# A change to a kernel

A Trainium2 kernel in Tile. Each change is traced through the code before it is run; then its result is given, and at the end why.

## The inputs

From the reference program:

~~~python
D_MODEL = 1024
BATCH = 1
SEQ = 2048
DEPTH = 1
DEC_BATCH = 8
DEC_SEQ = 16
PAST_LEN = 128
CHUNK = 64
GDN_HEADS = 4
GDN_HEAD_DIM = 128
GDN_WIDTH = GDN_HEADS * GDN_HEAD_DIM
SC_WIDTH = D_MODEL - GDN_WIDTH
GDN_CONV = 4
SC_CONV = 3
D_FF = -(-8 * D_MODEL // (3 * 256)) * 256
EPS = 1e-6
OFF_QKV = 3 * GDN_WIDTH
OFF_Z = OFF_QKV + GDN_WIDTH
OFF_B = OFF_Z + GDN_HEADS
OFF_A = OFF_B + GDN_HEADS
OFF_SB = OFF_A + SC_WIDTH
OFF_SC = OFF_SB + SC_WIDTH
IN_DIM = OFF_SC + SC_WIDTH
kernel_name = 'hybrid_gdn_shortconv_stream_step'
_drawn_inputs = setup_inputs
def setup_inputs(seed: int = 0) -> dict:
    key = jax.random.key(seed)
    ks = jax.random.split(key, 24)
    f32 = jnp.float32
    def nrm(k, shape, scale):
        return jax.random.normal(k, shape, f32) * scale
    def gain(k, shape):
        return 1.0 + 0.02 * jax.random.normal(k, shape, f32)
    dt = jnp.exp(jax.random.uniform(ks[9], (DEPTH, GDN_HEADS), f32, np.log(1e-3), np.log(1e-1)))
    return {
        'x_prompt': nrm(ks[0], (BATCH, SEQ, D_MODEL), 1.0),
        'x_sample': nrm(ks[1], (DEC_BATCH, DEC_SEQ, D_MODEL), 1.0),
        'cache_gdn_conv': nrm(ks[2], (DEPTH, DEC_BATCH, GDN_CONV - 1, 3 * GDN_WIDTH), 1.0),
        'state_gdn': nrm(ks[3], (DEPTH, DEC_BATCH, GDN_HEADS, GDN_HEAD_DIM, GDN_HEAD_DIM), 0.05),
        'cache_sc_conv': nrm(ks[4], (DEPTH, DEC_BATCH, SC_CONV - 1, SC_WIDTH), 1.0),
        'norm_mix_pre': gain(ks[5], (DEPTH, D_MODEL)),
        'w_in': nrm(ks[6], (DEPTH, D_MODEL, IN_DIM), D_MODEL ** -0.5),
        'conv_qkv_w': nrm(ks[7], (DEPTH, GDN_CONV, 3 * GDN_WIDTH), GDN_CONV ** -0.5),
        'a_log': jnp.log(jax.random.uniform(ks[8], (DEPTH, GDN_HEADS), f32, 1.0, 16.0)),
        'dt_bias': dt + jnp.log(-jnp.expm1(-dt)),
        'gdn_norm_w': gain(ks[10], (DEPTH, GDN_HEAD_DIM)),
        'conv_sc_w': nrm(ks[11], (DEPTH, SC_CONV, SC_WIDTH), SC_CONV ** -0.5),
        'w_o': nrm(ks[12], (DEPTH, D_MODEL, D_MODEL), D_MODEL ** -0.5),
        'norm_mix_post': gain(ks[13], (DEPTH, D_MODEL)),
        'norm_ffn_pre': gain(ks[14], (DEPTH, D_MODEL)),
        'w_gate': nrm(ks[15], (DEPTH, D_MODEL, D_FF), D_MODEL ** -0.5),
        'w_up': nrm(ks[16], (DEPTH, D_MODEL, D_FF), D_MODEL ** -0.5),
        'w_down': nrm(ks[17], (DEPTH, D_FF, D_MODEL), D_FF ** -0.5),
        'norm_ffn_post': gain(ks[18], (DEPTH, D_MODEL)),
    }
def setup_inputs(seed=0):
    import zlib
    import numpy as np
    out = dict(_drawn_inputs(seed))
    spreads = {}
    factors = {'gdn_norm_w': 5.744, 'norm_mix_post': 3.327, 'norm_ffn_pre': 3.429, 'norm_ffn_post': 5.037}
    for name, (base, spread) in spreads.items():
        noise = np.random.default_rng([zlib.crc32(name.encode()), seed]).standard_normal(out[name].shape)
        drawn = base * np.exp(spread * noise) if base else spread * noise
        out[name] = __import__('jax').numpy.asarray(drawn.astype(out[name].dtype))
    for name, factor in factors.items():
        out[name] = (out[name] * factor).astype(out[name].dtype)
    return out
~~~

## The kernel

This version passes the check below. Parts that the changes do not touch are left out, as marked.

~~~python
from contextlib import ExitStack
import numpy as np
import concourse.bass as bass
import concourse.tile as tile
from concourse import mybir
from concourse._compat import with_exitstack
F32 = mybir.dt.float32
F32R = mybir.dt.float32r
BF16 = mybir.dt.bfloat16
AF = mybir.ActivationFunctionType
ALU = mybir.AluOpType
PSUM = bass.MemoryType.PSUM
DRAM = bass.MemoryType.DRAM
P = 128
D = 1024
KD = D // P
H = 4
DFF = 2816
NF = DFF // P
NT = 17
SAMPLE = 16
NS = 8
LS = 16
EPS = 1e-6
NEG = -1.0e30
GROUPS = [[0, 1, 2, 3], [4, 5, 6, 7], [8, 9, 10], [11, 12, 16], [13, 14, 15]]
PLACE = {t: (gi, i) for gi, g in enumerate(GROUPS) for i, t in enumerate(g)}
MAXT = max(len(g) for g in GROUPS)
W1 = MAXT * P
WF = max(W1, 2 * P + NS * (LS + 3))
RAWG = -1
# ... lines 32 to 40 stand in the diff
TLS = True
O_SPLIT = 7
NPD, NPT, NPG = 3, 2, 2
NR, NKV, NACC = 3, 2, 3
XKB = 4
NHX = 2
NWB = 12
NDA = 6
NDR = 4
NWE = 4
NSP = 2
NDQ = 12
NDW = 21
FGROUPS = [list(range(0, 6)), list(range(6, 12)), list(range(12, 17))]
FPLACE = {t: (gi, i) for gi, g in enumerate(FGROUPS) for i, t in enumerate(g)}
FCHUNKS = [range(0, 4), range(4, 8), range(8, 12), range(12, 16), range(16, 22)]
FCH = {f: (ch, kk) for ch, c in enumerate(FCHUNKS) for kk, f in enumerate(c)}
# ... lines 58 to 60 left out
def shape_constants():
# ... lines 62 to 66 left out
    same = (i[:, None] // LS) == (i[None, :] // LS)
# ... lines 68 to 71 left out
    c[:, 640:648] = (i[:, None] // LS) == np.arange(NS)[None, :]
# ... lines 73 to 76 left out
def kernel_body(
    ctx: ExitStack,
# ... lines 79 to 99 left out
):
    nc = tc.nc
    V, A, G, T = nc.vector, nc.scalar, nc.gpsimd, nc.tensor
# ... lines 103 to 105 left out
    mixs = [dram.tile([P, 4, len(g) * P], F32, name=f"mixs{gi}") for gi, g in enumerate(GROUPS)]
    wsplit = [dram.tile([P, 2, KD, P], F32, name=f"wsplit{j}") for j in range(28)]
    hTd = [dram.tile([P, KD, len(g) * P], F32, name=f"hTd{gi}") for gi, g in enumerate(FGROUPS)]
    partd = [[dram.tile([len(g) // 2, P, 7, len(c) // 2, P], F32, name=f"partd{gi}_{ch}") for ch, c in enumerate(FCHUNKS)]
             for gi, g in enumerate(FGROUPS)]
    lastd = [dram.tile([P, 2, len(c) // 2, P], F32, name=f"lastd{ch}") for ch, c in enumerate(FCHUNKS)]
# ... lines 112 to 124 left out
    def rstd(small, ss, n, scale, eps, tag):
        m = small.tile([P, n], F32, tag=tag[0] + "m", name=tag + "m")
        V.tensor_scalar(out=m, in0=ss, scalar1=scale, scalar2=eps, op0=ALU.mult, op1=ALU.add)
        r = small.tile([P, n], F32, tag=tag + "r", name=tag + "r")
        G.tensor_tensor(out=r, in0=m, in1=neghalf[:, :n], op=ALU.pow)
        return r
    def mm3(ps, pairs):
        n = len(pairs)
        for i, (l, r) in enumerate(pairs):
            T.matmul(ps, l, r, start=(i == 0), stop=(i == n - 1))
    ps_o, ps_a = ExitStack(), ExitStack()
    ps_p = ctx.enter_context(ExitStack())
    with ExitStack() as ph:
# ... lines 138 to 141 left out
        small = ph.enter_context(tc.tile_pool(name="small", bufs=2))
# ... lines 143 to 158 left out
        mark = {}
        early_w, early_m, last_stores = [], [], []
        inner = ph.enter_context(ExitStack())
        psg = inner.enter_context(tc.tile_pool(name="psg", bufs=NPG, space=PSUM))
        pso = inner.enter_context(tc.tile_pool(name="pso", bufs=8 - NPD - NPT - NPG, space=PSUM))
        hp = inner.enter_context(tc.tile_pool(name="hp", bufs=KD + NHX))
        wp = inner.enter_context(tc.tile_pool(name="wp", bufs=2))
        cp = inner.enter_context(tc.tile_pool(name="cp", bufs=2))
        h4 = lambda a: a.rearrange("p (h d) -> p h d", h=H)
        sl = lambda a: a.rearrange("p (s l) -> p s l", s=NS)
        def bc(a):
            return a.unsqueeze(2).broadcast_to([P, H, P])
        def xbuf():
            return cp.tile([P, W1], F32, tag="xk", name="xk", bufs=XKB)
        def diagonal(r, n):
            rg = xbuf()
            V.tensor_mul(rg[:, :n * P].rearrange("p (t i) -> p t i", t=n), ident.unsqueeze(1).broadcast_to([P, n, P]),
                         r.unsqueeze(2).broadcast_to([P, n, P]))
            return rg
        def spread(rg, n):
            c = n * P
            ps = tbank()
            T.matmul(ps[:, :c], ones, rg[:, :c], start=True, stop=True)
            rb = small.tile([P, W1], F32, tag="rb", name="rb")
            A.copy(rb[:, :c], ps[:, :c])
            return rb
        def split(xk, k, c, hi, lo):
            h = hp.tile([P, W1], F32R, tag="hi", name="hi")
            l = hp.tile([P, W1], F32R, tag="lo", name="lo")
            mark["hi"] = A.activation(h[:, :c], xk[:, :c], AF.Copy, scale=g_pre[:, k:k + 1])
            V.scalar_tensor_tensor(l[:, :c], xk[:, :c], g_pre[:, k:k + 1],
                                   h[:, :c].bitcast(F32), op0=ALU.mult, op1=ALU.subtract)
            hi.append(h)
            lo.append(l)
        def x_rows_load(tiles, i, nx):
            if not i:
                nx["ss"] = small.tile([P, 2 * MAXT], F32, tag="xss", name="xss")
                nx["hi"], nx["lo"], nx["xk"] = [], [], []
            nx["xt"] = []
            for q in range(2):
                xt = cp.tile([P, W1], F32, tag="x", name="xt")
                with tc.issue_after(wloads[-1].ins):
                    nc.sync.dma_start(out=xt, in_=x[tiles[i], :, q * 512:(q + 1) * 512])
                nx["xt"].append(xt)
        def x_rows(i, nx):
            for q, xt in enumerate(nx["xt"]):
                acc = nx["ss"][:, q * MAXT + i:q * MAXT + i + 1]
                with tc.issue_after(mark["A"].ins):
                    A.activation(xt, xt, AF.Square, accum_out=acc)
        def x_factors(tiles, nx):
# ... lines 209 to 211 left out
            nx["rg"] = diagonal(rstd(small, ss[:, :n], n, 1.0 / D, EPS, "x"), n)
        def x_spread(tiles, nx):
            nx["rb"] = spread(nx["rg"], len(tiles))
        def x_load(tiles, k, nx):
            c, (gi, _) = len(tiles) * P, PLACE[tiles[0]]
            xk = xbuf() if k < KD - 2 else cp.tile([P, W1], F32, tag="x", name="xt")
            o = sum(len(g) for g in GROUPS[:gi]) * P
            with tc.issue_after(wloads[-1].ins):
                nc.sync.dma_start(out=xk[:, :c], in_=xT[k, :, o:o + c])
            nx["xk"].append(xk)
        def x_norm(tiles, k, nx):
            c, xk = len(tiles) * P, nx["xk"][k]
            with tc.issue_after(mark["V"].ins):
                V.tensor_mul(xk[:, :c], xk[:, :c], nx["rb"][:, :c])
        def x_split(tiles, k, nx):
            split(nx["xk"][k], k, len(tiles) * P, nx["hi"], nx["lo"])
        wloads = []
        stores = []
        def weights(j, gi):
            w2 = wp.tile([P, 2, KD, P], F32R, tag="w2", name="w2", bufs=3)
            wh, wl = w2[:, 0], w2[:, 1]
            late = j % 4 == 3
            if not (gi <= late or (gi == RAWG and j % 2)):
                wloads.append(nc.sync.dma_start(out=w2.bitcast(F32), in_=wsplit[j]))
                while stores:
                    stores.pop()()
                return wh, wl
            wr = wp.tile([P, KD, P], F32, tag="wr", name="wr", bufs=2)
            parts = 1 if wloads else 2
            for q in range(parts):
                c = slice(KD // parts * q, KD // parts * (q + 1))
                wload = nc.sync.dma_start(out=wr[:, c], in_=w_in[j, :, c])
                mark["cast"] = A.copy(wh[:, c], wr[:, c])
                mark["rest"] = V.tensor_tensor(out=wl[:, c], in0=wr[:, c], in1=wh[:, c].bitcast(F32), op=ALU.subtract)
            wloads.append(wload)
            while stores and len(wloads) > 3:
                stores.pop(0)()
# ... lines 249 to 255 stand in the diff
                j, gi = order.pop(0)
                pending.append((j, *weights(j, gi)))
        def matmuls(ps, w, hi, lo, c, ks):
            wh, wl = w
            for k in ks:
                for l, r in ((wh, hi), (wh, lo), (wl, hi)):
                    T.matmul(ps[:, :c], l[:, k, :], r[k][:, :c], start=(k == 0 and r is hi and l is wh), stop=(k == KD - 1 and l is wl))
        def taps(acc, raw, w, n):
            for d in range(n - 1):
                r = V.scalar_tensor_tensor(acc, raw(d), w[:, d:d + 1], acc, op0=ALU.mult, op1=ALU.add)
            return r
        def evacuate(out, src, rb, a, b):
            if rb is None:
# ... lines 269 to 274 stand in the diff
            n = len(tiles)
            npr = sum(t != SAMPLE for t in tiles)
            c, pc = n * P, npr * P
            w = cw[:, ci, :]
            acc = cp.tile([P, WF], F32, tag="acc", name="acc", bufs=NACC)
            R = cp.tile([P, 3 + WF], F32, tag="R", name="R", bufs=NR)
            f = pc
            G.tensor_copy(R[:, 0:3], hist[:, ci, :])
            evacuate(R[:, 3:3 + pc], ps[:, :pc], rb, 0, pc)
            G.tensor_copy(hist[:, ci, :], R[:, pc:pc + 3])
            if npr < n:
                f = pc + NS * (3 + LS)
                Rs = segments(R, pc, 3, 3 + LS)
                V.tensor_copy(Rs[:, :, 0:3], cch[:, ci])
# ... lines 289 to 301 stand in the diff
                T.transpose(ps[:, i * P:(i + 1) * P], src[:, i * P:(i + 1) * P], ident)
            return ps, ps[:, :n * P].rearrange("p (t d) -> p t d", d=P)
        def sumsq(ps, n, ss, h):
            sq = cp.tile([P, W1], F32, tag="cs", name="sq")
            A.activation(sq[:, :n * P], ps[:, :n * P], AF.Square)
            V.tensor_reduce(out=ss[:, :4 * n].rearrange("p (t h) -> p h t", h=H)[:, h], in_=sq[:, :n * P].rearrange("p (t d) -> p t d", d=P),
                            axis=AX.X, op=ALU.add)
        def sm(nm, w=4 * MAXT):
            return small.tile([P, w], F32, tag=nm, name=nm)
        def finish_block(j, ps, g):
            tiles, n, rb = g["tiles"], g["n"], g["rb"]
            c = n * P
            pc = g["npr"] * P
            kind, h = BLOCKS[j]
            if kind == "k":
                o = gp.tile([P, W1], F32, tag="kT", name="kT", bufs=H)
                conv_qkv(tiles, 4 + h, ps, o, rb)
                g["kT"].append(o)
                def later():
                    tb, t3 = turned(o, n)
                    sumsq(tb, n, g["ssk"], h)
                    A.copy(g["kt"][:, h, :n], t3)
                return later
            if kind == "q":
                o = gp.tile([P, W1], F32, tag="qT", name="qT", bufs=H)
                conv_qkv(tiles, h, ps, o, rb)
                g["qT"].append(o)
                def later():
                    tb, _ = turned(o, n)
                    sumsq(tb, n, g["ssq"], h)
                return later
            if kind == "v":
                raw = cp.tile([P, W1], F32, tag="vraw", name="vraw", bufs=NKV)
                conv_qkv(tiles, 8 + h, ps, raw, rb)
                def later():
                    _, t3 = turned(raw, n)
                    for i in range(n):
                        A.activation(g["vt"][:, h, i], t3[:, i], AF.Copy, scale=g["rt"][:, 4 * i + h:4 * i + h + 1])
                return later
            if kind == "z":
                src = ps[:, :c]
                if rb is not None:
# ... lines 344 to 355 stand in the diff
                cs = g["cs"]
                g["acc"] = acc = cp.tile([P, WF], F32, tag="acc", name="acc", bufs=NACC)
                u = cp.tile([P, 3 + WF], F32, tag="R", name="u", bufs=NR)
                f = pc
                G.tensor_copy(u[:, 0:2], shist[:, h, :])
                V.tensor_mul(u[:, 2:2 + pc], cs[:, :pc], ps[:, :pc])
                G.tensor_copy(shist[:, h, :], u[:, pc:pc + 2])
                if pc < c:
                    f = pc + NS * (2 + LS)
                    us = segments(u, pc, 2, 2 + LS)
                    V.tensor_copy(us[:, :, 0:2], sch[:, h])
                    V.tensor_mul(us[:, :, 2:], v(cs), v(ps))
                    V.tensor_copy(sch[:, h], us[:, :, LS:LS + 2])
                mark["A"] = A.activation(acc[:, :f], u[:, 2:2 + f], AF.Copy, scale=w[:, 2:3])
                mark["V"] = taps(acc[:, :f], lambda d: u[:, d:d + f], w, 3)
            if kind == "B":
                acc = g["acc"]
                last = h == 3 and g["gi"] + 1 == len(GROUPS)
                yo = wk.tile([P, W1], F32, tag="ye", name="yo") if last else cp.tile([P, W1], F32, tag="cs", name="yo")
                V.tensor_mul(yo[:, :pc], acc[:, :pc], ps[:, :pc])
                if pc < c:
                    V.tensor_mul(v(yo), segments(acc, pc, 0, 2 + LS)[:, :, 2:], v(ps))
                if rb is not None:
                    V.tensor_mul(yo[:, :c], yo[:, :c], rb[:, :c])
                if last:
                    last_stores.append((mixs[g["gi"]][:, h, :], yo[:, :c]))
                else:
                    nc.scalar.dma_start(out=mixs[g["gi"]][:, h, :], in_=yo[:, :c])
        def gate_matmuls(hi, lo, n, ks=range(KD), ps=None):
            ps = ps or bank()
            for k in ks:
                for v in (hi, lo):
                    T.matmul(ps[:16, :n * P], wba[:, k, :], v[k][:, :n * P], start=(k == 0 and v is hi), stop=(k == KD - 1 and v is lo))
            return ps
        def gate_products(g, ps=None):
            n, c = g["n"], g["n"] * P
            ps = ps or gate_matmuls(g["hi"], g["lo"], n)
            bsb = xbuf()[:16]
            src = ps[:16, :c]
            if g["rb"] is not None:
                src = bsb[:, :c]
                V.tensor_mul(src, ps[:16, :c], g["rb"][:16, :c])
            A.activation(bsb[:, :c], src, AF.Identity, scale=gsct[:, 0:1], bias=gbia[:, 0:1])
            g["bsb"] = bsb
        def gate_rates(g):
            n, bsb = g["n"], g["bsb"]
            ps = bank()
            for i in range(n):
                T.transpose(ps[:, i * 16:(i + 1) * 16], bsb[:, i * P:(i + 1) * P], ident[:16, :16])
# ... lines 405 to 413 left out
            A.activation(e[:, :m], ab[:, :m], AF.Exp, scale=-1.0)
# ... lines 415 to 426 left out
        def gate_sums(g):
# ... lines 428 to 430 left out
            q = 4 * g["npr"]
            T.matmul(ps[:, 0:q], tri_p, gg[:, 0:q], start=True, stop=True)
            T.matmul(ps[:, 64:64 + q], ones, gg[:, 0:q], start=True, stop=True)
            if g["npr"] < n:
                T.matmul(ps[:, q:q + 4], tri_s, gg[:, q:q + 4], start=True, stop=True)
                T.matmul(ps[:, 64 + q:64 + q + 4], blk_s, gg[:, q:q + 4], start=True, stop=True)
# ... lines 437 to 440 left out
                T.matmul(ps[:, 128:128 + 4 * NS], ones, gs, start=True, stop=True)
# ... lines 442 to 444 left out
            with tc.issue_after(A.activation(tl[:, :m], tl[:, :m], AF.Exp).ins):
                A.activation(eG[:, :m], ps[:, :m], AF.Exp)
                A.activation(eL[:, :m], ps[:, 64:64 + m], AF.Exp)
                if g["npr"] < n:
# ... lines 449 to 451 left out
                A.activation(sb[:, :m].rearrange("p (t h) -> p t h", h=H), g["sp3"][:, :n, 0:4], AF.Exp, scale=-1.0)
# ... lines 453 to 455 left out
        def gate_decay(g):
# ... lines 457 to 459 left out
            T.transpose(ps[:m, :P], nG[:, :m], ident)
            rw = small.tile([4 * MAXT, P], F32, tag="rw", name="rw", bufs=1)
            V.tensor_scalar_mul(rw[:m], ps[:m, :P], -1.0)
            grow = dram.tile([4 * MAXT, P], F32, name=f"grow{g['gi']}")
# ... lines 464 to 466 left out
        def decay_mask(g, i):
            dt, nG, t = g["dt"], g["nG"], g["tiles"][i]
            with tc.issue_after(mark["V"].ins):
# ... lines 470 to 477 left out
        def key_norms(g):
# ... lines 479 to 481 left out
            G.tensor_tensor(out=rt[:, :m], in0=ssk[:, :m], in1=half[:, :m], op=ALU.pow)
# ... lines 483 to 486 left out
        def pair_keys(g, i):
            c = slice(i * P, (i + 1) * P)
            ps = bank()
            for h in range(H):
                T.matmul(ps[:, h * P:(h + 1) * P], g["kT"][h][:, c], g["kT"][h][:, c], start=True, stop=True)
            V.tensor_mul(AU[:, i], h4(ps), g["dt"][:, i])
        def pair_queries(g, i):
            c = slice(i * P, (i + 1) * P)
            ps = bank()
            for h in range(H):
                T.matmul(ps[:, h * P:(h + 1) * P], g["kT"][h][:, c], g["qT"][h][:, c], start=True, stop=True)
            V.tensor_mul(g["dt"][:, i], h4(ps), g["dt"][:, i])
        def solve_load(g):
            n = g["n"]
            As, Ts = (wk.tile([P, NS * (P + LS)], F32, tag=nm, name=nm) for nm in ("As", "Ts"))
            Ts = Ts[:, :512]
            with tc.issue_after(wloads[-1].ins):
                nc.sync.dma_start(out=Ts, in_=half_eye)
            pk = wk.tile([P, H, P], F32, tag="kl", name="pk").rearrange("p h c -> p (h c)").rearrange("p (i x) -> p i x", i=32)
            if n < MAXT:
                G.memset(pk, 0.0)
            if g["npr"] < n:
                G.memset(U[:, g["npr"]], 0.0)
            for b in range(4):
                r = slice(32 * b, 32 * b + 32)
                A.copy(pk[r, :, :4 * n], AU[r, :n, :, r].rearrange("p t h i -> p i (t h)"))
# ... lines 513 to 524 left out
        def solve_store(g):
            utd = wk.tile([P, NS * (P + LS)], F32, tag="As", name="utd")
# ... lines 527 to 530 left out
        def level_a(g):
            n, npr, ud, td = g["n"], g["npr"], g["ud"], g["td"]
            ps = bank()
            for i in range(npr):
                for h in range(H):
                    q = (4 * i + h) * 32
                    for b in (0, 64):
                        r1, r2 = slice(b, b + 32), slice(b + 32, b + 64)
                        T.matmul(ps[r2, q:q + 32], AU[r1, i, h, r2], td[r1, i, h, :], start=True, stop=True)
            xs = wk.tile([P, NS * (P + LS)], F32, tag="Ts", name="xs")[:, :1024].rearrange("p (t h c) -> p t h c", t=MAXT, h=H)
            for b in (32, 96):
                ins = A.copy(xs[b:b + 32, :npr, :, 0:32], ps[b:b + 32, 0:128 * npr].rearrange("p (t h c) -> p t h c", t=npr, h=H))
            with tc.issue_after(ins.ins):
                for b in range(2):
                    r = slice(32 * b, 32 * b + 32)
                    A.copy(AU[r, :npr, :, r], td[r, :npr])
                for b in range(4):
                    r = slice(32 * b, 32 * b + 32)
                    (V.tensor_copy if g["gi"] else A.copy)(U[r, :n, :, r], ud[r, :n])
            g["xs"] = xs
        def level_b(g):
            npr, ud, xs = g["npr"], g["ud"], g["xs"]
            ps = bank()
            for i in range(npr):
                for h in range(H):
                    q = (4 * i + h) * 32
                    for b in (0, 64):
                        r1, r2 = slice(b, b + 32), slice(b + 32, b + 64)
                        T.matmul(ps[r2, q:q + 32], ud[r2, i, h, :], xs[r2, i, h, 0:32], start=True, stop=True)
                        T.matmul(ps[r1, q:q + 32], xs[r2, i, h, 0:32], ud[r2, i, h, :], start=True, stop=True)
            p4 = lambda r: ps[r, 0:128 * npr].rearrange("p (t h c) -> p t h c", t=npr, h=H)
            for b in (0, 64):
                r1, r2 = slice(b, b + 32), slice(b + 32, b + 64)
                V.tensor_scalar_mul(U[r1, :npr, :, r2], p4(r1), -1.0)
                if b == 0:
                    V.tensor_scalar_mul(AU[r2, :npr, :, r1], p4(r2), -1.0)
            G.memset(AU[0:32, :npr, :, 32:64], 0.0)
        LO, HI = slice(0, 64), slice(64, 128)
        def halves(npr):
            return [(a, min(2, npr - a)) for a in range(0, npr, 2)]
        def level_c(g):
            xs = wk.tile([P, NS * (P + LS)], F32, tag="Ts", name="xs")[:, :1024].rearrange("p (t h c) -> p t h c", t=MAXT, h=H)
            for a, m in halves(g["npr"]):
                ps = bank()
                for i in range(m):
                    for h in range(H):
                        q = (4 * i + h) * 64
                        T.matmul(ps[HI, q:q + 64], AU[LO, a + i, h, HI], AU[LO, a + i, h, LO], start=True, stop=True)
                A.copy(xs[HI, a:a + m], ps[HI, 0:256 * m].rearrange("p (t h c) -> p t h c", t=m, h=H))
            g["xs"] = xs
        def level_d(g):
            xs = g["xs"]
            for a, m in halves(g["npr"]):
                ps = bank()
                for i in range(m):
                    for h in range(H):
                        q = (4 * i + h) * 64
                        T.matmul(ps[LO, q:q + 64], xs[HI, a + i, h, :], U[HI, a + i, h, HI], start=True, stop=True)
                V.tensor_scalar_mul(U[LO, a:a + m, :, HI], ps[LO, 0:256 * m].rearrange("p (t h c) -> p t h c", t=m, h=H), -1.0)
        def out_norm(g, i, o):
# ... lines 591 to 597 left out
            for h in range(H):
                A.activation(o[:, h], o[:, h], AF.Copy, scale=f[:, h:h + 1])
        def out_turn(g, i, o):
            ps = tbank()
            for h in range(H):
                T.transpose(ps[:, h * P:(h + 1) * P], o[:, h, :], ident)
            ot = wk.tile([P, H, P], F32, tag="ot", name="ot")
            V.scalar_tensor_tensor(ot, h4(ps), g_hd, g["sz"][:, :, i * P:(i + 1) * P], op0=ALU.mult, op1=ALU.mult)
            if i + 1 < g["npr"] or g["gi"] + 1 < len(GROUPS):
                nc.scalar.dma_start(out=mixo[g["tiles"][i]], in_=ot)
            else:
                last_stores.append((mixo[g["tiles"][i]], ot))
        def tail_keys(g, i):
            kl = wk.tile([P, H, P], F32, tag="kl", name="kl")
            for h in range(H):
                A.activation(kl[:, h], g["kt"][:, h, i], AF.Copy, scale=g["tl"][:, 4 * i + h:4 * i + h + 1])
            return kl
        def chunk(g, i):
# ... lines 616 to 618 left out
            for h in range(H):
                T.matmul(ps[:, h * P:(h + 1) * P], g["kT"][h][:, c], S[:, h, :], start=True, stop=True)
# ... lines 621 to 626 left out
            for h in range(H):
                T.matmul(ps[:, h * P:(h + 1) * P], g["qT"][h][:, c], S[:, h, :], start=True, stop=True)
            o = wk.tile([P, H, P], F32, tag="o", name="o", bufs=2)
            for h in range(H):
                A.activation(o[:, h], ps[:, h * P:(h + 1) * P], AF.Copy, scale=g["eG"][:, 4 * i + h:4 * i + h + 1])
# ... lines 632 to 634 left out
            for h in range(H):
                T.matmul(ps[:, h * P:(h + 1) * P], U[:, i, h, :], r[:, h, :], start=True, stop=True)
            yt = wk.tile([P, H, P], F32, tag="yt", name="yt")
            A.copy(yt, h4(ps))
            yield
            ps = bank()
            for h in range(H):
                T.matmul(ps[:, h * P:(h + 1) * P], kl[:, h, :], yt[:, h, :], start=True, stop=True)
# ... lines 643 to 648 left out
            for h in range(H):
                T.matmul(ps[:, h * P:(h + 1) * P], g["dt"][:, i, h, :], yt[:, h, :], start=True, stop=True)
# ... lines 651 to 656 left out
        def sample_start(g, i):
            kz, qz = (wk.tile([P, NS * (P + LS)], F32, tag=tg, name=nm).rearrange("p (s x) -> p s x", s=NS)
                      for tg, nm in (("As", "kz"), ("Ts", "qz")))
            G.memset(kz, 0.0)
            G.memset(qz, 0.0)
            kl = AU[:, MAXT - 1]
            G.tensor_tensor(out=kl, in0=g["kt"][:, :, i, :], in1=bc(g["tl"][:, 4 * i:4 * i + 4]), op=ALU.mult)
# ... lines 664 to 666 left out
        def sample_head(g, i, h):
# ... lines 668 to 672 left out
            G.tensor_copy(kz[:, :, 0:LS], sl(g["kT"][h][:, c]))
            G.tensor_copy(qz[:, :, 0:LS], sl(g["qT"][h][:, c]))
            yield
            ps = bank()
            for z, q in ((kz, 0), (qz, P)):
                f = z.rearrange("p s x -> p (s x)")
                for s in range(NS):
                    T.matmul(ps[:, q:q + P], f[:, s * P:(s + 1) * P], st[:, s, :], start=(s == 0), stop=(s == NS - 1))
# ... lines 681 to 685 left out
            T.matmul(ps[:, :P], U[:, i, h, :], r[:, h, :], start=True, stop=True)
            A.copy(yt[h], ps[:, :P])
            yield
            ps = bank()
            T.matmul(ps[:, :P], g["dt"][:, i, h, :], yt[h], start=True, stop=True)
            V.tensor_add(o[:, h, :], o[:, h, :], ps[:, :P])
            for q, ye in enumerate(smp["ye"]):
                V.tensor_mul(ye, yt[h].unsqueeze(1).broadcast_to([P, 4, P]), bc(smask[:, 4 * q:4 * q + 4]))
            yield
            for q, ye in enumerate(smp["ye"]):
                ps = bank()
                T.matmul(ps, kl[:, h, :], ye.rearrange("p s v -> p (s v)"), start=True, stop=True)
                sq = st[:, 4 * q:4 * q + 4, :]
                V.tensor_mul(sq, sq, bc(g["eLs"][:, NS * h + 4 * q:NS * h + 4 * q + 4]))
                V.tensor_add(sq, sq, h4(ps))
            nc.scalar.dma_start(out=state_s[:, h].rearrange("s k v -> k s v"), in_=st)
            yield
        def new_group(gi, hi, lo, rb):
            tiles = GROUPS[gi]
            g = dict(gi=gi, tiles=tiles, n=len(tiles), npr=sum(t != SAMPLE for t in tiles), hi=hi, lo=lo, rb=rb,
# ... lines 706 to 709 left out
            return g
        def plan(g, nx, events):
            gi, n, npr = g["gi"], g["n"], g["npr"]
            def at(t, f, *a):
                events.setdefault(t, []).append(lambda: f(*a))
            def thread(ts, gen):
                for t in ts:
                    at(t, next, gen, None)
            if gi:
                at(2, gate_products, g)
            rates, sums, decay, mask, norms, pairs, load, store, levels, chunks = PLAN[gi]
            at(rates, gate_rates, g)
            at(sums, gate_sums, g)
            at(decay, gate_decay, g)
            at(norms, key_norms, g)
            for i in range(n):
# ... lines 726 to 732 stand in the diff
            at(store, solve_store, g)
            for t, f in zip(levels, (level_a, level_b, level_c, level_d)):
                at(t, f, g)
            t = chunks
            if npr < n:
                at(t, sample_start, g, npr)
                for h in range(H):
                    u = t + 1 + 7 * h
                    thread((u - (2 if h else 4), u, u + 3, u + 5, u + 7, u + 9), sample_head(g, npr, h))
                at(u + 10, lambda: out_norm(g, npr, smp["o"]))
# ... lines 743 to 749 stand in the diff
                for i in range(m):
                    at(43 + 4 * i, x_rows_load, tiles, i, nx)
                    at(46 + 4 * i, x_rows, i, nx)
                b = 47 + 4 * m + (0 if gi else 3)
                at(b - 3, x_factors, tiles, nx)
                at(b, x_spread, tiles, nx)
                ts = [62, 65, 68, 69, 70, 71, 72, 73]
                for k in range(KD):
                    at(ts[k], x_load, tiles, k, nx)
                    if k < NHX:
                        at(max(ts[k], b) + 3, x_norm, tiles, k, nx)
                        at(max(ts[k], b) + 4, x_split, tiles, k, nx)
                    else:
                        at(max(ts[k], b) + 4, x_norm, tiles, k, nx)
            else:
                at(64, ahead, g)
        def ahead(g):
            kt, vt, sz = (g[nm][:, :, MAXT - 1] if nm != "sz" else g[nm][:, :, W1 - P:] for nm in ("kt", "vt", "sz"))
            early_w[:] = [(U[:, MAXT - 1], AU[:, MAXT - 1]), (g["dt"][:, MAXT - 1], kt)]
            for k, halves in enumerate(early_w):
                for q, v in enumerate(halves):
                    nc.sync.dma_start(out=v, in_=w_o[k, :, 512 * q:512 * q + 512].rearrange("p (h c) -> p h c", h=H))
            early_m[:] = [vt, sz]
            nc.sync.dma_start(out=vt, in_=mixo[0])
            gi, i = PLACE[0]
            nc.sync.dma_start(out=sz, in_=mixs[gi][:, :, i * P:(i + 1) * P])
        def next_rows(gi, nx):
            tiles = GROUPS[gi]
            for k in range(NHX, KD):
                x_split(tiles, k, nx)
        region = ph.enter_context(ExitStack())
        region.enter_context(tc.manual_schedule(engines={mybir.EngineType.PE}))
        tiles = GROUPS[0]
        n = len(tiles)
# ... lines 784 to 789 stand in the diff
            nc.sync.dma_start(out=raw, in_=xs0[k])
            raws.append(raw)
            if not k:
                fetch()
            split(raw, k, c, hi, lo)
        fetch()
        for k, raw in enumerate(raws):
            if k % 2:
                sq = cp.tile([P, W1], F32, tag="cs" if k < 4 else "vraw", name="sq", bufs=2 if k < 4 else NKV)
            else:
                sq = xbuf()
                sqs.append(sq)
            with tc.issue_after(mark["cast"].ins), tc.issue_after(mark["rest"].ins):
                if k in (1, 3):
                    V.tensor_mul(sq[:, :c], raw, raw)
                else:
# ... lines 806 to 823 stand in the diff
        wba_r = vec[:, 77:141].rearrange("p (k c) -> p k c", c=8)
        gsct, gbia = vec[:16, 145:146], vec[:16, 146:147]
        cch = gp.tile([P, 12, NS, 3], F32, name="cch")
        sch = gp.tile([P, 4, NS, 2], F32, name="sch")
        hist = gp.tile([P, 12, 3], F32, name="hist")
        shist = gp.tile([P, 4, 2], F32, name="shist")
        G.memset(hist, 0.0)
        G.memset(shist, 0.0)
        nega = gp.tile([P, 4], F32, name="nega")
        wba = gp.tile([P, KD, 16], F32R, name="wba")
        with tc.issue_after(mark["hi"].ins):
            A.copy(wba[:, :, 0:8], wba_r)
            A.activation(nega, vec[:, 141:145], AF.Exp)
# ... lines 837 to 847 stand in the diff
                nc.sync.dma_start(out=masks, in_=consts[:, 256:904])
        events = {9: [constants]}
        def caches():
            with tc.issue_after(wloads[-1].ins):
                nc.sync.dma_start(out=cch, in_=cache_c)
                nc.sync.dma_start(out=sch, in_=cache_s)
        for gi, tiles in enumerate(GROUPS):
            if gi == 1:
                events.setdefault(30, []).append(caches)
            g = new_group(gi, hi, lo, rb)
            if gi == 0:
                g["rb2"] = rb2
# ... lines 860 to 866 stand in the diff
                ps = firsts[slot] if early else psd.tile([P, 512], F32, tag="d", name="dbank")
                for s, ks in enumerate((range(0, 3), range(3, 6), range(6, 8))):
                    if not early:
                        matmuls(ps, w, hi, lo, c, ks)
                    if s == 2:
# ... lines 872 to 882 stand in the diff
                next_rows(gi + 1, nx)
                hi, lo, rb = nx["hi"], nx["lo"], None
            events = {t - 3 * len(BLOCKS): f for t, f in events.items()}
            if SAMPLE in tiles:
                nc.scalar.dma_start(out=conv_s, in_=cch)
                nc.scalar.dma_start(out=sc_s, in_=sch)
        for t in sorted(events):
            for f in events[t]:
                f()
        region.close()
        nc.scalar.dma_start(out=state_p, in_=now["S"])
        nc.scalar.dma_start(out=conv_p, in_=hist)
        nc.scalar.dma_start(out=sc_p, in_=shist)
        inner.close()
        op = ps_o.enter_context(tc.tile_pool(name="op", bufs=1, reuse_waits="tile", side="right"))
        oa = ps_a.enter_context(tc.tile_pool(name="oa", bufs=1, reuse_waits="tile", side="right"))
# ... lines 899 to 901 left out
        spare = [op.tile([P, D], F32, tag="hx", name="hx"), op.tile([P, KD, P], F32, tag="ht", name="ht"),
                 oa.tile([P, KD, P], F32, tag="mr", name="mr")]
        wo = {k: [oa.tile([P, D], F32R, name=f"{nm}{k}") for nm in ("woh", "wol")] for k in reversed(range(KD))}
        woh, wol = ([wo[k][q] for k in range(KD)] for q in range(2))
        ready_m = []
        def mix_split(v):
            mh = oa.tile([P, KD // 2, P], F32R, tag="mh", name="mh", bufs=3)
            ml = oa.tile([P, KD // 2, P], F32R, tag="ml", name="ml", bufs=3)
            A.copy(mh, v)
            V.tensor_sub(ml, v, mh.bitcast(F32))
            return mh, ml
        for k in range(KD):
            wh, wl = wo[k]
            if k < len(early_w):
                for q, v in enumerate(early_w[k]):
                    a, b = (h4(w[:, 512 * q:512 * q + 512]) for w in (wh, wl))
                    A.copy(a, v)
                    V.tensor_sub(b, v, a.bitcast(F32))
            else:
                wr = op.tile([P, D], F32, tag="xo", name="wor", bufs=2)
                nc.sync.dma_start(out=wr, in_=w_o[k])
                A.copy(wh, wr)
                V.tensor_sub(wl, wr, wh.bitcast(F32))
            if k < 2:
                ready_m.append(mix_split(early_m[k]))
# ... lines 927 to 929 left out
        def o_load(t):
            mr = None
            if t:
                m = oa.tile([P, KD, P], F32, tag="mr", name="mr") if t > 1 else spare[2]
# ... lines 934 to 941 left out
        def o_tile(t):
            mr, xt = rows_in.pop(t)
# ... lines 944 to 947 left out
            for kh in range(2):
                mh, ml = halves_m[kh]
                for j in range(4):
                    k = 4 * kh + j
                    for ci, (m_, w_) in enumerate(((mh, woh), (mh, wol), (ml, woh))):
                        for n in range(2):
                            T.matmul(pss[n], m_[:, j, :], w_[k][:, n * 512:(n + 1) * 512],
                                     start=(k == 0 and ci == 0), stop=(k == KD - 1 and ci == 2))
# ... lines 956 to 963 left out
                omark["V"] = V.tensor_add(xt[:, c], xt[:, c], pss[n])
# ... lines 965 to 969 left out
        def o_rows(t, xt, ss):
# ... lines 971 to 976 left out
            ht = op.tile([P, KD, P], F32, tag="ht", name="ht") if t else spare[1]
            for n in range(2):
                ps = pft.tile([P, 512], F32, tag="t", name="ftbank")
                for q in range(4):
                    k = 4 * n + q
                    T.transpose(ps[:, q * P:(q + 1) * P], hx[:, k * P:(k + 1) * P], ident)
# ... lines 983 to 996 left out
    def down_chunk(ch):
        c = len(FCHUNKS[ch]) // 2
        def load(q):
            r = []
            for f in (FCHUNKS[ch][2 * q], FCHUNKS[ch][2 * q + 1]):
                t = dr.tile([P, D], F32, tag="dr", name="dr", bufs=4)
                with tc.issue_after(wl[0].ins) if not dring else ExitStack():
# ... lines 1004 to 1006 left out
        def part(i, q):
# ... lines 1008 to 1025 left out
            with tc.issue_after(cast[0].ins) if cast else ExitStack():
                A.copy(w[0], v)
            e = V if n % 3 == 2 else G
# ... lines 1029 to 1031 left out
        for lo in range(0, c, 2):
            qs = range(lo, min(lo + 2, c))
# ... lines 1034 to 1040 left out
    def prep_step(n):
        for _ in range(n):
            if dprep:
                try:
                    next(dprep[0])
                except StopIteration:
                    dprep.pop(0)
    dorder = range(len(FCHUNKS))
    late = ctx.enter_context(ExitStack())
    KH = KD // 2
    PARTS = ("B11", "T3", "T1", "T2", "B21", "T4", "B22")
    HW = max(len(g) for g in FGROUPS) * P // 2
    with ExitStack() as ph:
        ks = ctx.enter_context(tc.tile_pool(name="ks", bufs=1, reuse_waits="tile"))
        fp = ph.enter_context(tc.tile_pool(name="fp", bufs=1, reuse_waits="tile"))
        def ffn_load(gi, fs):
            hw = len(FGROUPS[gi]) * P // 2
            for k in range(KD):
                h = fs.tile([P, 2 * HW], F32, tag="h", name="fh", bufs=KD)
# ... lines 1060 to 1064 left out
        def ffn_sums(gi, hs, fs):
            hw = len(FGROUPS[gi]) * P // 2
            t3, t2 = [], []
            for k in range(KH):
                b11, b12, b21, b22 = blocks(gi, hs, k)
                t3.append(fs.tile([P, HW], F32, tag="t3", name="ft3", bufs=KH)[:, :hw])
                V.tensor_sub(t3[k], b22, b12)
                V.tensor_sub(b12, b12, b11)
                t2.append(fs.tile([P, HW], F32, tag="t2", name="ft2", bufs=KH)[:, :hw])
                V.tensor_sub(t2[k], b22, b12)
            return t3, t2
        def ffn_prep(gi, hs, sums=None, fs=None):
# ... lines 1077 to 1079 left out
            for nm in PARTS:
                for k in range(KH):
                    b11, b12, b21, b22 = blocks(gi, hs, k)
                    if nm == "T3" and not sums:
                        t3.append(fs.tile([P, HW], F32, tag="t3", name="ft3", bufs=KH)[:, :hw])
# ... lines 1085 to 1091 left out
                    v = t3[k] if nm == "T3" else {"B11": b11, "B21": b21, "B22": b22, "T1": b12}.get(nm, t2[k])
                    h = fp.tile([P, HW], F32R, tag=f"xh{nm}{k}", name="xh")
                    l = fp.tile([P, HW], F32R, tag=f"xl{nm}{k}", name="xl")
                    A.copy(h[:, :hw], v)
                    V.tensor_sub(l[:, :hw], v, h[:, :hw].bitcast(F32))
                    X[nm][0].append(h)
                    X[nm][1].append(l)
                yield X
        with tc.tile_pool(name="fs", bufs=1, reuse_waits="tile") as fs:
            hload = ffn_load(0, fs)
            hs = [next(hload) for _ in range(KH)]
# ... lines 1103 to 1105 left out
            for i in range(len(PARTS)):
                with tc.issue_after(omark["A"].ins), tc.issue_after(omark["V"].ins):
# ... lines 1108 to 1116 left out
        def gu_weights(gi, f):
            pool = fb if (gi * NF + f) % 2 else fe
            rg = pool.tile([P, D], F32, tag="rg", name="rg")
            ru = pool.tile([P, D], F32, tag="ru", name="ru")
            a11, a12, a21, a22 = rg[:, :512], rg[:, 512:], ru[:, :512], ru[:, 512:]
            e0 = V if gi else G
# ... lines 1123 to 1125 left out
            elif gi:
                nc.sync.dma_start(out=rg, in_=w_gu[f, 0].rearrange("p k c -> p (k c)"))
# ... lines 1128 to 1166 left out
        def gu_start(gi, f, X):
            hw = len(FGROUPS[gi]) * P // 2
            g_, f_, W, _ = fpend[0]
# ... lines 1170 to 1182 left out
        def gate_up(gi, f, X, banks):
            n = len(FGROUPS[gi])
            hw = n * P // 2
            g_, f_, W, _ = fpend.pop(0)
# ... lines 1187 to 1220 left out
            gmark["V"] = V.tensor_mul(v2, s7, c12)
# ... lines 1222 to 1236 left out
        for gi in range(len(FGROUPS)):
# ... lines 1238 to 1274 left out
    with ExitStack() as ph:
        da = ph.enter_context(tc.tile_pool(name="da", bufs=1, reuse_waits="tile"))
        dn = ph.enter_context(tc.tile_pool(name="dn", bufs=1, reuse_waits="tile"))
        MC = max(len(c) for c in FCHUNKS)
        def acc_add(dst, ps, eng=V):
# ... lines 1280 to 1295 left out
        def split(v, e, first=False):
            n = v.shape[-1]
            a = da.tile([P, 2, MC * P // 2], F32R, tag="as", name="as", bufs=NDA)
            ins = A.copy(a[:, 0, :n], v)
# ... lines 1300 to 1317 left out
        def finish(v, places, tail=False, hold=False):
# ... lines 1319 to 1326 left out
            for h in range(2):
                ins = V.tensor_mul(v[:, h], v[:, h], gpo[:, 512 * h:512 * h + 512])
            def rest(h, ins=None):
                c = slice(512 * h, 512 * h + 512)
                with tc.issue_after(ins.ins) if ins else ExitStack():
                    ins = V.scalar_tensor_tensor(xt[:, c], v[:, h], r, xt[:, c], op0=ALU.mult, op1=ALU.add)
# ... lines 1333 to 1338 left out
            for h in range(2):
                if tail:
                    held_rows[0](h, ins)
                ins = rest(h)
# ... lines 1343 to 1347 left out
        def down_pair(ch, u, last):
# ... lines 1349 to 1354 left out
            if u not in acc:
                acc[u] = dn.tile([P, 4, 512], F32, name=f"acc{gi}_{j}")
# ... lines 1357 to 1374 left out
        def down_single(ch, u):
            src = lastd[ch]
            a1, a2 = load_parts(src, 0, 2)
            if u not in acc:
                acc[u] = dn.tile([P, 2, 512], F32, name="accs")
# ... lines 1380 to 1396 left out
        acc, held_rows = {}, []
# ... lines 1398 to 1412 left out
def pack(i):
# ... lines 1414 to 1421 left out
    order = [("k", h) for h in range(4)] + [("v", h) for h in range(4)] + [("q", h) for h in range(4)]
# ... lines 1423 to 1448 left out
def kernel(**inputs):
# ... lines 1450 to 1453 left out
    for name, a in pack(inputs).items():
        arrays[f"in_{name}"] = a
        args.append(nc.dram_tensor(f"in_{name}", a.shape, mybir.dt.from_np(a.dtype), kind="ExternalInput").ap())
    for name, shape in _OUTS:
        args.append(nc.dram_tensor(f"out_{name}", shape, F32, kind="ExternalOutput").ap())
# ... lines 1459 to 1472 left out
~~~

## The check

Each version is built for the chip and then run in the instruction-level simulator with its race detector on. The run must end, and the outputs must be finite and agree with the reference within bounds. A version can fail by a data race, a semaphore race, a deadlock, NaN or inf, wrong values, a read of memory that it has not written, or a refusal by the build. The simulator fills memory that was never written with NaN and refuses most reads of bytes that still belong to an earlier tile. Tile gives a tile its slot at its first write; tiles of one tag take their slots in the order in which the code first writes them, while other ready work may be reordered; a deadlock over slots is found when the kernel is built.

## Change 1, to the kernel above

~~~diff
--- before.py
+++ after.py
@@ -32,9 +32,10 @@
 AX = mybir.AxisListType
 BLOCKS = [(kind, h) for kind in "kvqz" for h in range(H)] + [(kind, b) for b in range(4) for kind in "CHB"]
 SEQS = ([0, 12, 1, 13, 2, 14, 3, 15, 8, 16, 9, 17, 10, 4, 11, 5, 18, 6, 19, 7, *range(20, 28)],
+        [16, 17, 18, *range(0, 4), *range(8, 12), *range(12, 16), *range(4, 8), *range(19, 28)],
         [*range(0, 4), *range(8, 12), *range(12, 16), *range(4, 8), *range(16, 28)])
-PLAN = {0: (13, 19, 21, 25, 31, 32, 36, 49, (61, 63, 65, 67), 68),
-        1: (6, 12, 15, 19, 17, 24, 29, 42, (45, 48, 50, 52), 55),
+PLAN = {0: (13, 19, 21, 25, 31, 34, 38, 51, (63, 65, 67, 69), 71),
+        1: (15, 21, 24, 28, 26, 33, 38, 51, (55, 58, 60, 62), 65),
         2: (6, 12, 15, 21, 17, 27, 31, 47, (52, 55, 58, 60), 62),
         3: (6, 12, 15, 21, 17, 27, 31, 47, (53, 56, 59, 61), 63),
         4: (6, 12, 15, 21, 17, 27, 31, 47, (52, 55, 58, 60), 62)}
@@ -249,7 +250,7 @@
             if gi == late:
                 stores.append(lambda: nc.sync.dma_start(out=wsplit[j], in_=w2.bitcast(F32)))
             return wh, wl
-        order = [(j, gi) for gi in range(len(GROUPS)) for j in SEQS[gi > 0]]
+        order = [(j, gi) for gi in range(len(GROUPS)) for j in SEQS[min(gi, 2)]]
         pending = []
         def fetch():
             if order:
@@ -269,6 +270,11 @@
                 A.copy(out, src)
             else:
                 V.tensor_mul(out, src, rb[:, a:b] if len(out.shape) == 2 else sl(rb[:, a:b]))
+        held_silu = []
+        def flush(ins=None):
+            with tc.issue_after(ins.ins) if ins and held_silu else ExitStack():
+                while held_silu:
+                    held_silu.pop(0)()
         def segments(flat, pc, o, n):
             return flat[:, pc + o:pc + o + NS * n].rearrange("p (s x) -> p s x", s=NS)
         def conv_qkv(tiles, ci, ps, dst, rb):
@@ -289,13 +295,18 @@
                 evacuate(Rs[:, :, 3:], sl(ps[:, pc:c]), rb, pc, c)
                 V.tensor_copy(cch[:, ci], Rs[:, :, LS:LS + 3])
             if rb is None and npr == n:
-                A.activation(acc[:, :f], ps[:, :f], AF.Copy, scale=w[:, 3:4])
+                ins = A.activation(acc[:, :f], ps[:, :f], AF.Copy, scale=w[:, 3:4])
             else:
-                A.activation(acc[:, :f], R[:, 3:3 + f], AF.Copy, scale=w[:, 3:4])
+                ins = A.activation(acc[:, :f], R[:, 3:3 + f], AF.Copy, scale=w[:, 3:4])
+            flush(ins)
             mark["V"] = taps(acc[:, :f], lambda d: R[:, d:d + f], w, 4)
-            mark["A"] = A.activation(dst[:, :pc], acc[:, :pc], AF.Silu)
-            if npr < n:
-                A.activation(sl(dst[:, pc:c]), segments(acc, pc, 0, 3 + LS)[:, :, 3:], AF.Silu)
+            def silu():
+                mark["A"] = A.activation(dst[:, :pc], acc[:, :pc], AF.Silu)
+                if npr < n:
+                    A.activation(sl(dst[:, pc:c]), segments(acc, pc, 0, 3 + LS)[:, :, 3:], AF.Silu)
+            held_silu.append(silu)
+            if rb is not None:
+                flush()
         def turned(src, n):
             ps = tbank()
             for i in range(n):
@@ -344,12 +355,13 @@
                     src = g["sz"][:, h, :c]
                     V.tensor_mul(src, ps[:, :c], rb[:, :c])
                 mark["A"] = A.activation(g["sz"][:, h, :c], src, AF.Silu)
+                flush(mark["A"])
             w = scw[:, h, :]
             v = lambda a: sl(a[:, pc:c])
             if kind == "C":
                 g["cs"] = cs = cp.tile([P, W1], F32, tag="cs", name="cs")
                 if rb is None:
-                    A.copy(cs[:, :c], ps[:, :c])
+                    flush(A.copy(cs[:, :c], ps[:, :c]))
                 else:
                     V.tensor_mul(cs[:, :c], ps[:, :c], g["rb2"][:, :c])
             if kind == "H":
@@ -726,7 +738,7 @@
                 at(mask + i, decay_mask, g, i)
                 at(pairs + 3 * (i // 2) + i % 2 - 1, decay_scale, g, i)
                 at(pairs + 3 * (i // 2), pair_keys, g, i)
-                at((33 if gi else 52) + 3 * (i // 2), pair_queries, g, i)
+                at((52, 42, 33)[min(gi, 2)] + 3 * (i // 2), pair_queries, g, i)
             at(load, solve_load, g)
             for b in range(4):
                 at(load + 2 + 3 * b * (store - load - 2) // 13, solve, g, range(8 * b, min(31, 8 * b + 8)))
@@ -743,7 +755,7 @@
                 at(u + 15, lambda: out_turn(g, npr, smp["o"]))
             for i in range(npr):
                 thread((t, t + 2, t + 4, t + 10), chunk(g, i))
-                t = min(t + 6, 3 * len(BLOCKS) + 1)
+                t += 6
             if nx is not None:
                 tiles = GROUPS[gi + 1]
                 m = len(tiles)
@@ -784,6 +796,10 @@
         c = n * P
         hi, lo, sqs = [], [], []
         firsts = [psd.tile([P, 512], F32, tag="d", name="dbank") for _ in range(NPD)]
+        idle = xbuf().bitcast(F32R)
+        G.memset(idle.bitcast(F32), 0.0)
+        for _ in range(10):
+            T.matmul(firsts[0], idle[:, :P], idle, start=True, stop=True)
         raws = []
         for k in range(KD):
             raw = (U if k < 4 else AU)[:, k % 4].rearrange("p h c -> p (h c)")[:, :c]
@@ -806,18 +822,25 @@
                     A.activation(sq[:, :c], raw, AF.Square)
                 if k % 2:
                     squared = V.tensor_add(sqs[-1][:, :c], sqs[-1][:, :c], sq[:, :c])
+                if k in (3, 7):
+                    sq = sqs.pop()
+                    squared = V.tensor_add(sqs[-1][:, :c], sqs[-1][:, :c], sq[:, :c])
+                if k == 7:
+                    sq = sqs.pop()
+                    squared = V.tensor_add(sqs[-1][:, :c], sqs[-1][:, :c], sq[:, :c])
         for k in range(KD):
             matmuls(firsts[0], pending[0][1:], hi, lo, c, [k])
         fetch()
         matmuls(firsts[1], pending[1][1:], hi, lo, c, range(KD))
-        matmuls(firsts[2], pending[2][1:], hi, lo, c, range(5))
         psn = tbank()
         for k, sq in enumerate(sqs):
             for i in range(n):
                 T.matmul(psn[:, 2 * i:2 * i + 1], sq[:, i * P:(i + 1) * P], ones[:, 0:1], start=(k == 0 and i == 0),
-                         stop=(k == 3 and i == n - 1), skip_group_check=True)
+                         stop=(i == n - 1), skip_group_check=True)
         rx = rstd(small, psn[:, :2 * n].rearrange("p (t c) -> p t c", c=2)[:, :, 0], n, 1.0 / D, EPS, "x")
         rg = diagonal(rx, n)
+        matmuls(firsts[2], pending[2][1:], hi, lo, c, range(5))
+        rb = spread(rg, n)
         matmuls(firsts[2], pending[2][1:], hi, lo, c, range(5, KD))
         cw = vec[:, 17:65].rearrange("p (c d) -> p c d", d=4)
         scw = vec[:, 65:77].rearrange("p (c d) -> p c d", d=3)
@@ -837,11 +860,8 @@
         with tc.issue_after(squared.ins):
             V.tensor_sub(wba[:, :, 8:16], wba_r, wba[:, :, 0:8].bitcast(F32))
             V.tensor_scalar_mul(nega, nega, -1.0)
-        gps = gate_matmuls(hi, lo, n, range(0, 4))
-        rb = spread(rg, n)
-        gate_matmuls(hi, lo, n, range(4, KD), gps)
+        gps = gate_matmuls(hi, lo, n)
         rb2 = small.tile([P, W1], F32, tag="rb2", name="rb2", bufs=1)
-        V.tensor_mul(rb2[:, :c], rb[:, :c], rb[:, :c])
         G.memset(U, 0.0)
         def constants():
             with tc.issue_after(wloads[-1].ins):
@@ -860,7 +880,7 @@
             nx = {} if gi + 1 < len(GROUPS) else None
             plan(g, nx, events)
             c = len(tiles) * P
-            for slot, j in enumerate(SEQS[gi > 0]):
+            for slot, j in enumerate(SEQS[min(gi, 2)]):
                 jj, *w = pending.pop(0)
                 assert jj == j
                 early = gi == 0 and slot < NPD
@@ -872,11 +892,12 @@
                         later = finish_block(j, ps, g)
                         if later:
                             kind = BLOCKS[j][0]
-                            wait = (7 if kind == "v" else 13) if not gi else 13 - n if kind == "q" else 10 - n
+                            wait = (7 if kind == "v" else 13) if not gi else {"q": 13 - n, "k": 8, "v": 7}.get(kind)
                             events.setdefault(3 * slot + wait, []).insert(0, later)
                         fetch()
                         if gi == 0 and slot == 0:
                             gate_products(g, gps)
+                            V.tensor_mul(rb2[:, :c], rb[:, :c], rb[:, :c])
                     for f in events.pop(3 * slot + s, ()):
                         f()
             if nx is not None:
~~~

### Trace

1. Hunks in order.
 - SEQS/PLAN: group 1 gets its own block order (16, 17, 18 first), and groups 0 and 1 get new event times.
 - `order` indexes `SEQS[min(gi, 2)]`.
 - `held_silu`/`flush` are new. conv_qkv defers its Silu, which touches tags acc, kT, qT and vraw.
 - z and C blocks flush.
 - pair_queries moves to 52/42/33.
 - The chunk step loses its clamp.
 - `idle`: a new xk tile and ten matmuls into firsts[0].
 - The squares collapse into one tile. psn has one pass, and spread moves earlier.
 - gate_matmuls is one call, and the rb2 product moves to slot 0.
 - The main loop has new index and wait values.

2. Do weights and blocks agree for group 1? The list is 16, 17, 18, 0-3, 8-11, 12-15, 4-7, 19-27: 3+4+4+4+4+9 = 28, each block once. `order` and the slot loop use the same index, so `assert jj == j` holds. C0, H0, B0 keep their order, so `g["cs"]` and `g["acc"]` exist when read. Group 1's first block, j=16, has late False, so it reads `wsplit[16]`, stored in group 0. j=3, 7, ... still take the raw path at gi=1 and store then. The order is consistent.

3. Is every held Silu emitted before its reader? With rb None, the Silu of slot s is pushed at 3s+2 and emitted at the next flush.
 - Group 1: k0 is at slot 3 and is flushed by k1 at event 14; its `later` is at 9+8 = 17. k3 (slot 6) is flushed by q0 at 23, later 26. q3 (slot 10) is flushed by z0 at 35, later 30+9 = 39. v3 (slot 18) is flushed by C1 at slot 19, event 59, later 54+7 = 61.
 - Groups 2 to 4: k0 emitted at 5, later 8. q3 (slot 7) is flushed by z0 at 26. v3 (slot 15) is flushed by C0 at 50, later 52.
 - Group 0 has rb set, so `flush()` empties it at once.
 The last conv block is always followed by a z or C, so nothing crosses a group end. z, C, H and B show no `later`, so a None from `.get` is never added to an integer.

4. Does the closure bind the right objects? `silu` reads dst, acc, pc, c, npr, n, which are locals of one conv_qkv call; a later call makes new ones. For the sample group, the second activation writes the remaining columns of dst inside the same closure. The capture is right.

5. Can the delay starve slots? acc has NACC=3. acc(k1) is written, then the Silu of k0 is traced, so at most two are open. H0's acc in group 1 closes at B0 before k0; the v3 acc is flushed at C1 before H1's acc. vraw has two: v0 written at 3s+5 and read at 3s+7, v2 written at 3s+11. `issue_after` edges all point from an earlier traced ACT instruction to a later one. No cycle appears.

6. Do the previous group's readers precede the reused kT? Without the clamp, group 0's chunks start at 71, 77, 83, 89, with last stages at 93, 95, 97 and 99 for t+4 and t+10. In group 1's time, chunk 3 runs at 5, 7, 9, 15. It reads kT at its start, and group 1's first kT write is event 14. Its last dt read is at 9; group 1's decay_mask starts at 28. tl and eG are made at 21, AU is written at 33, U at level 55 and sz from slot 11 (event 35).
 Group 1's chunks are 65, 71, 77, 83; the last runs at 83, 1, 3, 9 of group 2. Group 2's kT starts at 5, kt at 8, sums at 12, dt at 15. `kl` is consumed in the stage at 3, so it is made by then. The exact lines of tail_keys' call are left out, but its consumer is printed. The reuse is ordered.

7. Are producers before consumers in the new PLAN rows?
 - Group 0: masks 25-28, decay_scale 33-37, pair_keys 34 and 37, load 38. Solves are at 40, 42, 45, 47 (11·3b//13) and store at 51. pair_queries at 52 and 55 overwrite dt after pair_keys. Levels are 63-69, chunks 71. The last v `later` is at slot 19, 57+7 = 64.
 - Group 1: rates 15, sums 21, decay 24. key_norms at 26 shares its event with k3's `later`, which `insert(0, later)` puts first. Masks 28-31, pair_keys 33 and 36, load 38, store 51. pair_queries at 42 and 45 follow q3's Silu at 35. Levels 55-62, chunks 65, vt done at 61.
 - Groups 2 to 4: k3's later is 9+8 = 17, equal to norms 17, again inserted first.

8. Is `idle` legal and initialised? xbuf gives [128, 512] F32, and GpSimd writes all of it as zeros in SBUF. The matmul reads 128 stationary columns and 512 moving, and writes 2 KiB, exactly one bank. Could the F32 writer of an F32R operand be refused? The passing weights do `dma_start(out=w2.bitcast(F32), ...)` and feed that tile to T.matmul as F32R, but that writer is a DMA rather than an engine. The Trainium skill does not say whether the builder treats a memset otherwise; zero needs no rounding. This stays a residual risk.
 firsts[0] then gets the real k=0 matmul with start=True. The PSUM page of the Trainium skill says such a matmul clears the bank's written bits and overwrites, so the zeros leave no trace. Both writers are TensorE on full 128 rows, and that engine's matmuls complete in program order.

9. Does the xk tag fit? XKB=4: idle, squares for k=0, 2, 4, then k=6 takes idle's slot after the ten matmuls, which precede everything on PE. s2 is freed at k=3, and rg finds a slot. The event-2 bsb of group 1 now lives to 15, and the next xbuf in that group is x_factors at 56. No shortage.

10. Is the square sum right? k=3 pops s2 into s0; at k=7 s6 goes into s4, then s4 into s0. One tile remains holding all eight. psn then runs k=0 only: i=0 starts and clears the bank's bits, i=1..3 write their own columns with bits clear and so overwrite, and stop falls at i=3. The old `stop=(k == 3 ...)` would never have fired, and it is changed. Values are complete.

11. Does the PE order wait on itself? After psn come five k of firsts[2], then spread, then k=5..7. spread needs rg, made by VectorE and GpSimd from psn, which is earlier on PE. psn and spread use two tbank tiles, NPT=2. The open accumulation in firsts[2] is in another bank, so spread's start does not clear it.

12. Is rb2 written before use? It is written at slot 0, event 2, from group 0's rb and the same c.

13. Weighing: every traced read follows its writer. The riskiest new access is `turned(o, n)` on a deferred Silu output, closed by the waits 8, 7 and 13-n against emission at 3s+5. The remaining doubt is the F32R view of a memset tile and unseen pool lines. The forecast is a pass.

Verdict before the run: it passes the check (chance of passing: 80 in 100).

### Result

The version passed the check. It also gave the right result on a Trainium2 chip.

## Why change 1 passed

A near version read memory that it had not written, or went out of bounds:

~~~text
RuntimeError: Attempt to read data for sbuf tensor qT_2822 (id: 378) accessed memory that's potentially conflicting with
  - qT_1149 (line 337, id: 166)
~~~

From that version to this one:

~~~diff
--- before.py
+++ after.py
@@ -739,5 +739,5 @@
                 at(pairs + 3 * (i // 2) + i % 2 - 1, decay_scale, g, i)
                 at(pairs + 3 * (i // 2), pair_keys, g, i)
-                at((33 if gi else 52) + 3 * (i // 2), pair_queries, g, i)
+                at((52, 42, 33)[min(gi, 2)] + 3 * (i // 2), pair_queries, g, i)
             at(load, solve_load, g)
             for b in range(4):
~~~

The easiest break is in group 1, whose order puts q3 (block 11) at slot 10 and z0 at slot 11. `conv_qkv` runs for q3 at event 32 but only queues its Silu in `held_silu`. That Silu is the only write of q3's `qT` tile, and it comes out at z0's `flush(mark["A"])`, event 35. The Silus of q0, q1 and q2 are out by 26, 29 and 32.

`pair_queries` reads `g["qT"][h]` for all four heads. The line `at((52, 42, 33)[min(gi, 2)] + 3 * (i // 2), pair_queries, g, i)` puts group 1's calls at 42 and 45, after 35. Group 2 and later keep 33, where q3 is slot 7 and its Silu comes out at 26; group 0 flushes at once.

The near version called it at 33 in group 1 too, two events before the write. Tile gives a slot at the first write, so `qT_2822`, likely group 1's q3, had no bytes of its own yet. The message names the read as conflicting with `qT_1149`, likely a group 0 tile of the same tag. The rule comes from the checker's slot statement and the message.

The trace in hindsight. The forecast was right. Step 7 decided it: "pair_queries at 42 and 45 follow q3's Silu at 35" is the ordering that the near version lacks.

Step 6 is false in "last stages at 93, 95, 97 and 99": the last chunk starts at 89 and its stages are 89, 91, 93 and 99. The 5, 7, 9, 15 that follow are right.

Step 3 is false in "always followed by a z or C": group 0's last conv block, 7, is followed by 20, which is H1; group 0 is safe only because `rb` is set and `flush()` runs at once.

Step 6's "last dt read" rests on left-out chunk lines. The result settles step 8's doubt: the build accepted the memset tile read as F32R.

To carry over. When a change defers a tile's only write to a later block's flush and also reorders blocks, recount per group the event of that flush against the event of every reader of the tile, the last head above all.
